# A change to a kernel

A Trainium2 kernel in raw Bass. Each change is traced through the code before it is run; then its result is given, and at the end why.

## The inputs

From the reference program:

~~~python
D_MODEL = 1024
BATCH = 1
SEQ = 256
DEPTH = 2
PLE_DIM = 256
ROPE_THETA = 10000.0
EPS = 1e-6
NEG_INF = -1e30
HEAD_DIM = 64
A_HEADS = 8
A_KV_GROUPS = 2
A_CMP_LEN = 32
A_CMP_STRIDE = 16
A_CMP_HIDDEN = 256
A_SEL_LEN = 64
A_TOPK = 16
A_WINDOW = 512
A_Q_CHUNK = 128
A_FORCE_BONUS = 1e4
B_HEADS = 8
B_KV_HEADS = 2
B_WINDOW = 128
B_BLOCK = 128
C_HEADS = 8
C_Q_RANK = 256
C_KV_RANK = 256
C_NOPE = 64
C_ROPE = 32
C_V = 64
C_Q_BLOCK = 128
D_FF = int(math.ceil(8 * D_MODEL / 3 / 256)) * 256
A_Q = A_HEADS * HEAD_DIM
A_KV = A_KV_GROUPS * HEAD_DIM
A_GATES = A_HEADS * 3
B_Q = B_HEADS * HEAD_DIM
B_KV = B_KV_HEADS * HEAD_DIM
IN_SIZES = (A_Q, A_KV, A_KV, A_KV, A_KV, A_KV, A_KV, A_GATES, B_Q, B_KV, B_KV, C_Q_RANK, C_KV_RANK, C_ROPE)
IN_COLS = sum(IN_SIZES)
A_OUT = A_HEADS * HEAD_DIM
B_OUT = B_HEADS * HEAD_DIM
C_OUT = C_HEADS * C_V
MEM_LEN = 256
CONV_WIDTH = 4
SSD_D_INNER = D_MODEL
SSD_HEAD_DIM = 64
SSD_HEADS = SSD_D_INNER // SSD_HEAD_DIM
SSD_GROUPS = 2
def setup_inputs(seed=0):
    out = dict(first_inputs(seed))
    for name, value in second_inputs(seed + 1).items():
        if name != "x":
            out[name + "_2"] = value
    return out
def setup_inputs(seed=0):
    import zlib
    import numpy as np
    out = dict(_drawn_inputs(seed))
    spreads = {}
    factors = {'a_cmp_pos_k': 5.27,
     'b_sinks': 5.005,
     'c_q_norm': 5.286,
     'c_kv_norm': 3.265,
     'ple_norm': 3.438,
     'norm_xattn_2': 8.0,
     'norm_mem_2': 8.0,
     'norm_ffn_2': 7.651,
     'norm_final_2': 8.698,
     'ssd_conv_b_2': 3.256,
     'ssd_norm_2': 4.419,
     'ml_conv_b_2': 4.407,
     'ml_i_bias_2': 64.0,
     'ml_norm_2': 7.428,
     'hgrn_lb_logits_2': 8.0,
     'hgrn_norm_2': 6.205}
    for name, (base, spread) in spreads.items():
        noise = np.random.default_rng([zlib.crc32(name.encode()), seed]).standard_normal(out[name].shape)
        drawn = base * np.exp(spread * noise) if base else spread * noise
        out[name] = __import__('jax').numpy.asarray(drawn.astype(out[name].dtype))
    for name, factor in factors.items():
        out[name] = (out[name] * factor).astype(out[name].dtype)
    return out
~~~

## The kernel

This version passes the check below. Parts that the changes do not touch are left out, as marked.

~~~python
from contextlib import ExitStack, contextmanager
import numpy as np
import concourse.bass as bass
from concourse import mybir
F32 = mybir.dt.float32
F32R = mybir.dt.float32r
I32 = mybir.dt.int32
U32 = mybir.dt.uint32
ALU = mybir.AluOpType
ACT = mybir.ActivationFunctionType
AX = mybir.AxisListType.X
P = 128
D = 1024
KT = D // P
T = 256
# ... lines 16 to 19 left out
HD = 64
BLK = 512
CHUNK_BLOCKS = 4
CHUNK = BLK * CHUNK_BLOCKS
ARENA = 28600
SLOTS = 8
N_CMP = (T - 32) // 16 + 1
# ... lines 27 to 29 left out
PE_HEADS, PE_KEYS, PE_TOP = 8, 128, 16
# ... lines 31 to 40 left out
    at, out = 0, {}
# ... lines 42 to 67 left out
def bc(ap, shape):
    return ap.to_broadcast(list(shape))
class Chain:
    def __init__(self, eng, sem):
        self.eng, self.sem, self.n = eng, sem, 0
    def note(self, ins):
        ins.then_inc(self.sem, 1)
        self.n += 1
    def sync(self):
        self.eng.wait_ge(self.sem, self.n)
# ... lines 78 to 85 left out
class Split:
    HIGH_SLOTS = 3
    def __init__(self, k, ph, start, without=0):
        self.k, self.ph = k, ph
        self.first, self.last = ph.first_chunk, k.next_chunk - without
        self.done = {"high": self.first, "low": self.first}
        self.high, self.end = k.at_parts(start, self.HIGH_SLOTS, CHUNK)
# ... lines 93 to 117 left out
    def low_for(self, dve, lin, n, ahead=2):
        for v in self.upto("low", lin, n, ahead):
            self.chunk_low(dve, v)
    def upto(self, part, lin, n, ahead):
        end = min(lin.chunk0 + -(-(n + 1) * lin.k // CHUNK_BLOCKS) + ahead, self.last)
# ... lines 123 to 129 left out
        self.whole, self.parts = whole, (high, low)
# ... lines 131 to 143 left out
    def sem(self, what):
        if what not in self.sems:
            self.sems[what] = self.kern.nc.alloc_semaphore(name=f"{self.name}_{what}_{self.kern.n_phases}")
        return self.sems[what]
# ... lines 148 to 157 left out
class Kernel:
# ... lines 159 to 174 left out
        self.ident = sb("ident", [P, P])
# ... lines 176 to 187 left out
        self.arena, self.arena_offset = sb_placed("arena", [P, ARENA])
        self.ring_low = [self.parts(f"ring_low{s}", ring_offset + s * CHUNK * 4, CHUNK)[:] for s in range(SLOTS)]
        self.hT_low = self.parts("hT_low", hT_offset, KT, T)[:]
        self.ps = stack.enter_context(nc.psum_tensor("ps", [P, 8, BLK], F32))
# ... lines 192 to 196 left out
    def at_parts(self, start, *shape):
        self.n_parts += 1
        end = start + int(np.prod(shape))
        assert end <= ARENA, (start, shape)
        return self.parts(f"parts{self.n_parts}", self.arena_offset + 4 * start, *shape)[:], end
    def at(self, start, *shape):
        n = int(np.prod(shape))
        assert start + n <= ARENA, (start, shape)
        view = self.arena[:, start:start + n]
        if len(shape) > 1:
            names = "abcde"[:len(shape)]
            view = view.rearrange(f"p ({' '.join(names)}) -> p {' '.join(names)}",
                                  **{c: s for c, s in zip(names[1:], shape[1:])})
        return view, -(-(start + n) // 8) * 8
    def p1(self, name, n=None):
        a, w = P1[name]
        v = self.par[:, a:a + w]
        return v if n is None else v.rearrange("p (a b) -> p a b", a=n)
# ... lines 215 to 242 left out
    def load_ahead(self, sp, ph, first=None, end=None):
        end = self.next_chunk if end is None else end
# ... lines 245 to 267 left out
    def linear_tok(self, pe, ph, lin, xT, widths=None, split=None, turned=None, between={}):
        for n in range(lin.n):
            self.linear_group(pe, ph, lin, xT, False, widths, split, n, turned, between)
    def linear_T(self, pe, ph, lin, xT, split=None, turned=None, between={}):
        for n in range(lin.n):
            self.linear_group(pe, ph, lin, xT, True, None, split, n, turned, between)
    def linear_group(self, pe, ph, lin, xT, feature_major, widths, split, n, turned=None, between={}):
# ... lines 275 to 278 left out
        for k in range(lin.k):
            if (n, k) in between:
                between[n, k](pe)
            if turned is not None and n == 0:
                pe.wait_ge(turned.split_ready, k + 1)
            block = n * lin.k + k
            v = lin.chunk0 + block // CHUNK_BLOCKS
            if split:
                if block % CHUNK_BLOCKS == 0:
                    pe.wait_ge(ph.sem("chunk_split"), v - split.first + 1)
# ... lines 289 to 301 left out
            else:
                width = widths[n] if widths else BLK
# ... lines 304 to 310 left out
    def linear_piece(self, pe, ph, lin, xT, split, n, ks, fs, turned, done):
# ... lines 312 to 316 left out
        for k in ks:
            if turned is not None:
                pe.wait_ge(turned.split_ready, k + 1)
            block = n * lin.k + k
            v = lin.chunk0 + block // CHUNK_BLOCKS
            pe.wait_ge(ph.sem("chunk_split"), v - split.first + 1)
# ... lines 323 to 332 left out
    def take(self, eng, ph, lin, n, release=True):
        g = lin.group0 + n
        eng.wait_ge(ph.sem("pair_done"), g + 1)
        block = n * lin.k + lin.k - 1
# ... lines 337 to 341 left out
        for _ in range(count):
            pe.matmul(self.ps[:, bank, 0:2 * P], self.ident[:], self.causal[:], start=True, stop=True)
    def transposes(self, pe, ph, name, groups, banks):
        for i, group in enumerate(groups):
            if i >= len(banks):
                pe.wait_ge(ph.sem(f"{name}_copied"), i - len(banks) + 1)
            for src, col in group:
                p, f = src.shape[0], int(np.prod(src.shape[1:]))
                last = pe.transpose(self.ps[0:f, banks[i % len(banks)], col:col + p], src, self.ident[0:p, 0:p])
            last.then_inc(ph.sem(f"{name}_turned"), 1)
    def turned(self, eng, ph, name, i, banks):
        eng.wait_ge(ph.sem(f"{name}_turned"), i + 1)
        return self.ps[:, banks[i % len(banks)], :]
    def root_table(self, act):
        act.activation(self.unit[:, 1:2], self.unit[:, 0:1], ACT.Sqrt)
    def rstd_vector_before(self, dve, ph, link, ss, ms, width, tag=""):
        ins = dve.tensor_scalar(ms, ss, 1.0 / width, EPS, ALU.mult, ALU.add)
        ins.then_inc(ph.sem("mean_ready" + tag), 1)
    def rstd_scalar(self, act, ph, link, ms, y, tag="", turn=1):
        act.wait_ge(ph.sem("mean_ready" + tag), turn)
        act.activation(y, ms, ACT.Sqrt).then_inc(ph.sem("rough_ready" + tag), 1)
    def rstd_vector_after(self, dve, ph, link, ms, y, t, tag="", turn=1):
        dve.wait_ge(ph.sem("rough_ready" + tag), turn)
# ... lines 365 to 369 left out
class Turned:
    def __init__(self, ph, sources, parts, diag=None, tag="mix_"):
        self.kern, self.sources, self.high, self.low, self.diag = ph.kern, sources, parts[0], parts[1], diag
        self.groups = len(sources) * KT // 2
        self.turned, self.high_ready, self.split_ready = (ph.sem(tag + what) for what in ("turned", "high_ready", "split_ready"))
        self.diag_ready = ph.sem(tag + "diag_ready") if diag is not None else None
    def bank(self, i):
        return self.kern.ps[:, 4 + i // 2 % 4, (i % 2) * T:(i % 2 + 1) * T]
    def turn(self, pe):
        if self.diag is not None:
            if self.tag == "norm_":
                self.kern.keep_busy(pe, 7, 6)
            pe.wait_ge(self.diag_ready, MT)
        for j in range(self.groups):
            if j >= 4:
                pe.wait_ge(self.split_ready, 2 * (j - 4) + 2)
            for i in (2 * j, 2 * j + 1):
                tile, f = self.sources[i // KT][0], i % KT
                for m in range(MT):
                    out, x = self.bank(i)[:, m * P:(m + 1) * P], tile[:, m, f * P:(f + 1) * P]
                    if self.diag is None:
                        last = pe.transpose(out, x, self.kern.ident[:])
                    else:
                        last = pe.matmul(out, x, self.diag[:, m, :], start=True, stop=True)
            last.then_inc(self.turned, 1)
    def make_high(self, act):
        for i in range(2 * self.groups):
            act.wait_ge(self.turned, i // 2 + 1)
            gain = self.sources[i // KT][1]
            act.activation(self.high[:, i, :], self.bank(i), ACT.Copy, scale=gain[:, i % KT:i % KT + 1]).then_inc(self.high_ready, 1)
# ... lines 400 to 405 left out
class Norm(Turned):
    def __init__(self, ph, x, gain, parts, diag, junk=None, tag="norm_", stat=0):
        super().__init__(ph, [(x, gain)], parts, diag[:, 0:MT * P].rearrange("p (m t) -> p m t", m=MT), tag)
        self.ph, self.x, self.tag = ph, x, tag
# ... lines 410 to 416 left out
    def statistics(self, dve, link):
# ... lines 418 to 421 left out
        for m in range(MT):
            dve.tensor_scalar(self.diag[:, m, :], self.kern.ident[:], self.y[:, m:m + 1], None, ALU.mult).then_inc(self.diag_ready, 1)
class LateNorm:
    HALF = KT // 2
    def __init__(self, ph, x, gain, parts, junk, tag, stat=0):
        self.ph, self.kern, self.x, self.gain, self.high, self.low, self.junk, self.tag = ph, ph.kern, x, gain, parts[0], parts[1], junk, tag
        self.ss, self.ms, self.y, self.t = (self.kern.stat[:, i, stat:stat + MT] for i in range(4))
        self.x_added, self.turned, self.high_ready, self.split_ready, self.squares_summed, self.root_ready = (
            ph.sem(tag + what) for what in ("x_added", "turned", "high_ready", "split_ready", "squares_summed", "root_ready"))
    def bank(self, i):
# ... lines 432 to 434 left out
    def turn(self, pe, half):
        pe.wait_ge(self.x_added, half + 1)
        for i in self.tiles(half):
            for m in range(MT):
                last = pe.transpose(self.bank(i)[:, m * P:(m + 1) * P], self.x[:, m, i * P:(i + 1) * P], self.kern.ident[:])
            if i % 2 == 1:
                last.then_inc(self.turned, 1)
    def make_high(self, act, half):
        for i in self.tiles(half):
            act.wait_ge(self.turned, i // 2 + 1)
            act.activation(self.high[:, i, :], self.bank(i), ACT.Copy, scale=self.gain[:, i:i + 1]).then_inc(self.high_ready, 1)
# ... lines 446 to 463 left out
        junk, _ = k.at(0, 2, D)
        with k.engines(ph) as block:
            @block.scalar
            def _(act):
                act.activation(junk[:, 0, :], k.x[:, 0, :], ACT.Square, accum_out=ss[:, 0:1]).then_inc(ph.sem("squares_summed"), 1)
                k.rstd_scalar(act, ph, None, ms, y)
            @block.vector
            def _(dve):
                link = Chain(dve, ph.sem("dve_chain"))
                link(dve.tensor_tensor_reduce(junk[:, 1, :], k.x[:, 1, :], k.x[:, 1, :], 1.0, 0.0, ALU.mult, ALU.add, ss[:, 1:2]))
                dve.wait_ge(ph.sem("squares_summed"), 1)
                k.rstd_vector_before(dve, ph, link, ss, ms, D)
                k.rstd_vector_after(dve, ph, link, ms, y, t)
                for m in range(MT):
                    dve.scalar_tensor_tensor(out=k.x[:, m, :], in0=k.x[:, m, :], scalar=y[:, m:m + 1], in1=k.gain_row[:],
                                             op0=ALU.mult, op1=ALU.mult)
def constants_phase(k):
    with k.phase("constants") as ph:
        pos, a = k.at(0, MT)
# ... lines 483 to 493 left out
            def _(sp):
                sp.dma_start(posi, k.dram["positions"]).then_inc(ph.sem("positions_loaded"), 16)
                sp.dma_start(freq, k.dram["freq"]).then_inc(ph.sem("freq_loaded"), 16)
                sp.dma_start(k.x[:], k.dram["x"]).then_inc(ph.sem("x_loaded"), 16)
                sp.dma_start(k.par[:], k.dram["params"][0]).then_inc(ph.sem("par_loaded"), 16)
                for s in range(SLOTS):
                    sp.dma_start(k.ring[:, s, :], k.dram["stream"][s]).then_inc(k.ring_full[s], 16)
                sp.wait_ge(ph.sem("x_loaded"), 16)
                sp.wait_ge(ph.sem("par_loaded"), 16)
            @block.gpsimd
            def _(pool):
                link = Chain(pool, ph.sem("pool_chain"))
                for tile, value in ((k.ident, 0.0), (k.ones, 1.0), (k.causal, 0.0), (k.band, 0.0),
                                    (k.cmp_mask, 0.0), (k.row_valid, 1.0), (k.upper, 1.0),
                                    (k.upper_add, 0.0), (k.chunk_upper, 1.0), (k.unit, 1.0)):
                    link.note(pool.memset(tile[:], value))
                link.sync()
                pool.sem_inc(ph.sem("unit_set"), 1)
                def select(tile, op, fill, base, pattern, channel):
                    link(pool.affine_select(out=tile, in_=tile, compare_op=op, fill=fill, base=base,
                                            pattern=pattern, channel_multiplier=channel))
                select(k.ident[:], ALU.not_equal, 1.0, 0, [[-1, P]], 1)
                select(k.causal[:], ALU.is_ge, NEG, P, [[-1, 2 * P]], 1)
                select(k.band[:], ALU.is_ge, NEG, P, [[-1, 2 * P]], 1)
                select(k.band[:], ALU.is_gt, NEG, 0, [[1, 2 * P]], -1)
                select(k.cmp_mask[:], ALU.is_ge, NEG, -31, [[P, MT], [-16, N_CMP]], 1)
                select(k.row_valid[:], ALU.is_ge, 0.0, -31, [[P, MT]], 1)
                select(k.upper[:], ALU.is_ge, 0.0, 0, [[1, P]], -1)
                select(k.upper_add[:], ALU.is_ge, NEG, 0, [[1, P]], -1)
                select(k.chunk_upper[:], ALU.is_ge, 0.0, 0, [[1, P]], -1)
                select(k.chunk_upper[:, HD:P], ALU.is_ge, 0.0, -HD, [[0, HD]], 1)
            @block.vector
            def _(dve):
                link = Chain(dve, ph.sem("dve_chain"))
                dve.wait_ge(ph.sem("positions_loaded"), 16)
                dve.wait_ge(ph.sem("freq_loaded"), 16)
                link(dve.tensor_copy(pos, posi))
                link(dve.tensor_tensor(ang, bc(pos.unsqueeze(2), [P, MT, 48]), bc(freq.unsqueeze(1), [P, MT, 48]), ALU.mult))
                link(dve.tensor_scalar(turns, ang, float(1 / (2 * np.pi)), None, ALU.mult))
                link(dve.tensor_copy(turnsi, turns))
                link(dve.tensor_copy(turns, turnsi))
                for part in two_pi:
                    link(dve.scalar_tensor_tensor(out=ang, in0=turns, scalar=-part, in1=ang, op0=ALU.mult, op1=ALU.add))
                for sign, op in ((-1.0, ALU.is_gt), (1.0, ALU.is_lt)):
                    link(dve.tensor_scalar(red, ang, float(-sign * np.pi), float(sign * 2 * np.pi), op, ALU.mult))
                    link(dve.tensor_tensor(ang, ang, red, ALU.add))
                pi = float(np.nextafter(np.float32(np.pi), np.float32(0)))
                link(dve.tensor_scalar(ang, ang, pi, -pi, ALU.min, ALU.max))
                link(dve.tensor_scalar(red, ang, -1.0, None, ALU.mult))
                link(dve.tensor_tensor(red, red, ang, ALU.max))
                link(dve.tensor_scalar(red, red, -1.0, float(np.pi / 2), ALU.mult, ALU.add))
                dve.sem_inc(ph.sem("angles_ready"), 1)
            @block.scalar
            def _(act):
                act.wait_ge(ph.sem("angles_ready"), 1)
                act.activation(k.rope[:, 0], red, ACT.Sin)
                act.activation(k.rope[:, 1], ang, ACT.Sin)
                act.wait_ge(ph.sem("unit_set"), 1)
                k.root_table(act)
def rotate(dve, link, x, out, cos, sin, t1, t2):
    _, mt, heads, width = x.shape
# ... lines 555 to 562 left out
    link.note(dve.tensor_tensor(out[:, :, :, 0:half], out[:, :, :, 0:half], t2, ALU.subtract))
    return dve.tensor_tensor(out[:, :, :, half:width], out[:, :, :, half:width], t1, ALU.add)
class Tiles1:
    def __init__(self, k):
        a = 0
        self.gT, a = k.at(a, 24, T)
        self.qaT, a = k.at(a, 4, T)
        self.qbT, a = k.at(a, 4, T)
        self.keysT, a = k.at(a, 3, T)
        self.kvcT, a = k.at(a, 2, T)
# ... lines 573 to 578 left out
        self.kcmpT, a = k.at(a, N_CMP)
        self.vcmp, a = k.at(a, 2, HD)
        self.vC, a = k.at(a, MT, 8, HD)
        self.oT_low, _ = k.at_parts(a, 3, 4, T)
        self.oT, a = k.at(a, 3, 4, T)
        shared = self.shared = a
        assert b <= shared
        self.rot, a = k.at(shared, MT, 3, 8, HD)
        self.kvc, a = k.at(a, MT, 2, P)
# ... lines 588 to 593 stand in the diff
        self.qC, a = k.at(latent, MT, 8, 96)
        self.kC, a = k.at(a, MT, 8, 96)
        self.cT, a = k.at(a, 4, T)
        self.cn, a = k.at(a, MT, 2, T)
# ... lines 598 to 607 stand in the diff
        self.nmax, a = k.at(a, 32, 4)
        self.merged_low, _ = k.at_parts(shared, KT, T)
        self.mergedT, a = k.at(shared, KT, T)
        self.tmp, a = k.at(a, 4, T)
        self.branch_end = a
        self.merged_high, _ = k.at_parts(0, KT, T)
        self.heads_high, b = k.at_parts(24 * T, 3, 4, T)
        assert b <= shared - 3 * 4 * T
def project_phase(k, z):
    with k.phase("project") as ph:
        lins = [ph.linear(n) for n in ("rot0", "rot1", "rot2", "values", "latents")]
        gates = ph.linear("gates")
        cos, sin = k.rope[:, 0, :, 0:32], k.rope[:, 1, :, 0:32]
        w_small = k.p1("w_small", KT)
# ... lines 622 to 627 stand in the diff
            def _(sp):
                k.load_ahead(sp, ph)
                if k.layer == 0:
                    sp.dma_start(k.gain_row[:], k.dram["gain_rows"][0]).then_inc(ph.sem("gain_loaded"), 16)
                    sp.wait_ge(ph.sem("gain_loaded"), 16)
            @block.tensor
            def _(pe):
                norm.turn(pe)
                for lin in lins:
                    k.linear_tok(pe, ph, lin, parts, split=split, turned=norm if lin is lins[0] else None)
                for m in range(MT):
                    for i, part in enumerate(parts):
                        for kt in range(KT):
# ... lines 641 to 654 stand in the diff
                norm.statistics(dve, link)
                split.first_low(dve, 1)
                norm.make_low(dve)
                for j in range(3):
                    split.low_for(dve, lins[j], 0)
                    pair, free = k.take(dve, ph, lins[j], 0)
                    x = pair.rearrange("p m (h d) -> p m h d", h=8)
                    if j == 1:
                        rotate(dve, link, x[:, :, 0:6, :], z.rot[:, :, 1, 0:6, :], cos, sin, z.t1[:, :, 0:6], z.t2[:, :, 0:6]
                               ).then_inc(ph.sem("keys_rotated"), 1)
                        dve.wait_ge(ph.sem("keys_rotated"), 1)
                        last = rotate(dve, link, x[:, :, 6:8, :], z.kvc[:, :, :, 0:HD], cos, sin,
                                      z.t1[:, :, 6:8], z.t2[:, :, 6:8])
                    else:
                        last = rotate(dve, link, x, z.rot[:, :, j], cos, sin, z.t1, z.t2)
# ... lines 670 to 686 stand in the diff
                norm.squares(act)
                split.first_high(act, 1)
                norm.make_high(act)
# ... lines 690 to 702 left out
                for n in range(gates.n):
                    split.high_for(act, gates, n)
                    pair, free = k.take(act, ph, gates, n)
                    act.activation(z.gT[:, 4 * n:4 * n + 4, :].rearrange("p a t -> p (a t)"),
                                   pair.rearrange("p a b -> p (a b)"), ACT.Sigmoid).then_inc(free, 1)
def latent_phase(k, z):
    with k.phase("latent") as ph:
        w1, qup, kvup = ph.linear("cmp_w1", grouped=False), ph.linear("q_up"), ph.linear("kv_up")
# ... lines 711 to 717 stand in the diff
        with k.engines(ph) as block:
# ... lines 719 to 728 stand in the diff
                for m in range(MT):
                    for j in range(2):
                        link(act.activation(z.cn[:, m, j], z.cqkv[:, m, j], ACT.Square,
# ... lines 732 to 749 left out
                        link(act.activation(z.vC[:, m, 4 * n:4 * n + 4, :], x[:, m, :, HD:P], ACT.Copy))
                    act.sem_inc(free, 1)
                act.sem_inc(ph.sem("keys_up"), 1)
# ... lines 753 to 767 stand in the diff
                dve.tensor_tensor(z.cn, z.cqkv, bc(y2.unsqueeze(3), [P, MT, 2, T]), ALU.mult).then_inc(ph.sem("latents_normed"), 1)
                for i in range(2):
                    bank = k.turned(dve, ph, "latents", i, [4, 5])
                    gain = k.p1(("cq_norm", "ckv_norm")[i])
                    dve.tensor_tensor(z.cT[:, 2 * i:2 * i + 2, :], bank.rearrange("p (a t) -> p a t", a=2),
                                      bc(gain.unsqueeze(2), [P, 2, T]), ALU.mult).then_inc(ph.sem("latents_turned_gained"), 1)
                dve.wait_ge(ph.sem("hidden_done"), 1)
                link(dve.tensor_copy(hid, k.ps[0:n4, 6, 0:T]))
# ... lines 776 to 781 left out
                dve.tensor_copy(z.hidT.rearrange("p j a n -> p (j a n)"), k.ps[:, 7, 0:2 * n4]).then_inc(ph.sem("hidden_ready"), 1)
                kpe = z.small[:, :, 0:32].unsqueeze(2)
                rotate(dve, link, kpe, z.kpr.unsqueeze(2), cos, sin, z.t3[:, :, 0:1], z.t4[:, :, 0:1]).then_inc(ph.sem("kpe_rotated"), 1)
                dve.wait_ge(ph.sem("kpe_rotated"), 1)
                link(dve.tensor_copy(z.kC[:, :, :, HD:96], bc(z.kpr.unsqueeze(2), [P, MT, 8, 32])))
# ... lines 787 to 789 left out
                c, s = bc(cos.unsqueeze(2), shape), bc(sin.unsqueeze(2), shape)
                link.note(dve.tensor_tensor(z.t3, x1, s, ALU.mult))
                link(dve.tensor_tensor(z.t4, x2, s, ALU.mult))
                link.note(dve.tensor_tensor(x1, x1, c, ALU.mult))
                link(dve.tensor_tensor(x2, x2, c, ALU.mult))
                link.note(dve.tensor_tensor(x1, x1, z.t4, ALU.subtract))
# ... lines 796 to 798 left out
                link(dve.tensor_copy(z.kcmpT, k.ps[:, 4, 0:N_CMP]))
                link(dve.tensor_copy(z.vcmp[0:N_CMP], k.ps[0:N_CMP, 5, 0:P].rearrange("p (a b) -> p a b", a=2)))
                dve.sem_inc(ph.sem("compressed_copied"), 1)
                for i in range(8):
                    bank = k.turned(dve, ph, "c", i, [4, 5])
                    dst = (z.qcT if i < 4 else z.kcT)[0:96, 2 * (i % 4):2 * (i % 4) + 2, :]
# ... lines 805 to 812 stand in the diff
                        k.wait_chunk(pe, v)
                    last = pe.matmul(k.ps[0:n4, 6, 0:T], z.win[:, step, :], k.ring[:, v % SLOTS, (step % 8) * T:(step % 8 + 1) * T],
                                     start=(step == 0), stop=(step == 31))
# ... lines 816 to 819 left out
                jobs = [[(z.cn[:, m, j, i * P:(i + 1) * P], i * T + m * P) for i in range(2) for m in range(MT)] for j in range(2)]
                k.transposes(pe, ph, "latents", jobs, [4, 5])
# ... lines 822 to 825 left out
                for j in range(2):
                    last = pe.transpose(k.ps[:, 7, j * n4:(j + 1) * n4], hid[:, j * P:(j + 1) * P], k.ident[0:n4, 0:n4])
# ... lines 828 to 830 left out
                for g in range(2):
                    for j in range(2):
                        pe.matmul(k.ps[HD * g:HD * g + HD, 4, 0:N_CMP], w2k[:, j, :], z.hidT[:, j, g, :],
                                  start=(j == 0), stop=(j == 1))
                for g in range(2):
                    for j in range(2):
                        last = pe.matmul(k.ps[0:N_CMP, 5, g * HD:(g + 1) * HD], z.hidT[:, j, 2 + g, :],
# ... lines 838 to 841 left out
                jobs = [[(src[:, m, 2 * j + i, :], i * T + m * P) for i in range(2) for m in range(MT)]
# ... lines 843 to 850 left out
        self.mask, self.coef, self.sink, self.add = mask, coef, sink, add
# ... lines 852 to 858 left out
def attention_phase(k, name, batches, probs, probsT, sums, nmax, out_banks):
    nb = len(batches)
    with k.phase(name) as ph:
# ... lines 862 to 865 left out
        with k.engines(ph) as block:
            @block.tensor
            def _(pe):
# ... lines 869 to 877 left out
                def turn(b):
                    bt = batches[b]
                    pe.wait_ge(ph.sem("probs_scaled"), b + 1)
                    if b >= 1:
                        pe.wait_ge(ph.sem("probs_turned_copied"), b)
                    for i, (k0, n) in enumerate(bt.key_tiles):
                        for h in range(4):
                            last = pe.transpose(k.ps[0:n, 4 + i, h * P:(h + 1) * P], probs[:, b % 3, h, k0:k0 + n], k.ident[:])
                    last.then_inc(ph.sem("probs_turned"), 1)
# ... lines 887 to 909 left out
            def _(dve):
                link = Chain(dve, ph.sem("dve_chain"))
                def mask(b):
# ... lines 913 to 926 left out
                    else:
                        if bt.mask is not None:
                            ins = dve.scalar_tensor_tensor(out=p, in0=s, scalar=bt.scale, in1=bc(bt.mask.unsqueeze(1), [P, 4, bt.n_keys]),
# ... lines 930 to 944 left out
                def scale(b):
# ... lines 946 to 954 left out
                    dve.tensor_tensor(p, p, bc(s.unsqueeze(2), [P, 4, bt.n_keys]), ALU.mult).then_inc(ph.sem("probs_scaled"), 1)
                def out(b):
# ... lines 957 to 959 left out
                    if bt.add:
                        dve.wait_ge(ph.sem("out_copied"), b)
                        ins = dve.tensor_tensor(bt.out, o, bt.out, ALU.add)
# ... lines 963 to 1009 left out
def back_phase(k, z):
    with k.phase("back") as ph:
# ... lines 1012 to 1014 left out
        g, _ = k.at(a, MT, D)
# ... lines 1016 to 1018 left out
        p_low, _ = k.at_parts(z.shared, 2, T)
# ... lines 1020 to 1022 left out
        split = Split(k, ph, z.branch_end)
# ... lines 1024 to 1030 left out
        parts = (high, k.hT_low)
# ... lines 1032 to 1035 left out
        with k.engines(ph) as block:
            @block.sync
            def _(sp):
                k.load_ahead(sp, ph, end=ffn_in.chunk0)
                sp.wait_ge(ph.sem("merged_split"), 2)
                sp.wait_ge(ph.sem("pair_done"), w_out.group0 + 2)
                sp.dma_start(pT, k.dram["pT"][k.layer]
                             ).then_inc(ph.sem("p_loaded"), 16)
                k.load_ahead(sp, ph, ffn_in.chunk0, gate.chunk0)
                sp.wait_ge(gate_norm.split_ready, KT)
                sp.dma_start(k.par[:], k.dram["params"][k.layer + 1]
                             ).then_inc(ph.sem("par_loaded"), 16)
                k.load_ahead(sp, ph, gate.chunk0)
                sp.wait_ge(ph.sem("par_loaded"), 16)
# ... lines 1050 to 1122 left out
            def _(dve):
# ... lines 1124 to 1147 left out
                for i, lin in enumerate(lins):
                    for n in range(2):
# ... lines 1150 to 1152 left out
                        gates = z.gT[:, KT * i + 4 * n:KT * i + 4 * n + 4, :]
                        part = z.mergedT[:, 4 * n:4 * n + 4, :]
                        to = part if i == 0 else z.tmp
                        dve.tensor_tensor(to, x, gates, ALU.mult).then_inc(free, 1)
# ... lines 1157 to 1170 left out
                for m in range(MT):
                    dve.tensor_scalar(diag[:, m, :], k.ident[:], norm.y[:, m:m + 1], None, ALU.mult).then_inc(ph.sem("diag_ready"), 1)
# ... lines 1173 to 1252 left out
        h_high, _ = k.at_parts(a, KT, T)
# ... lines 1254 to 1270 left out
        self.split = a
def even_mixer_phase(k, z):
    with k.phase("even_mixer") as ph:
        lx, lm, lz, lo = (ph.linear(n) for n in ("xbc", "xm", "ssd_z", "og"))
        G = 2
# ... lines 1276 to 1284 left out
        jobs = [[(z.xcT[:, 4 * j + i, m * P:(m + 1) * P], i * P) for i in range(4)] for m in range(MT) for j in range(2)]
        jobs.append([(z.xcT[:, KT + g, 0:P], g * P) for g in range(G)])
        steps = [(c, g) for c in range(MT) for g in range(G)]
# ... lines 1288 to 1290 left out
        parts = z.h_parts
        split = Split(k, ph, z.split)
        norm = Norm(ph, k.x, k.p2("norm_mix"), parts, z.og[:, 0, :])
        with k.engines(ph) as block:
            @block.sync
            def _(sp):
                k.load_ahead(sp, ph)
            @block.tensor
            def _(pe):
                def rows(s):
# ... lines 1301 to 1366 left out
            def _(pool):
                pool.memset(z.xbcT[:, :, 0:3], 0.0).then_inc(ph.sem("padded"), 1)
                pool.memset(z.xmT[:, :, 0:3], 0.0).then_inc(ph.sem("padded"), 1)
            @block.scalar
            def _(act):
# ... lines 1372 to 1426 left out
                for i in range(4):
                    bank = k.turned(act, ph, "x", i, [6, 7])
# ... lines 1429 to 1431 left out
                bank = k.turned(act, ph, "x", 4, [6, 7])
                act.activation(z.bmat.rearrange("p a b -> p (a b)"), bank[:, 0:G * P], ACT.Copy).then_inc(ph.sem("x_copied"), 1)
# ... lines 1434 to 1451 left out
            def _(dve):
# ... lines 1453 to 1463 left out
                def mask(s):
# ... lines 1465 to 1468 left out
                    rows = flat(6).rearrange("p (h l) -> p h l", l=P)
# ... lines 1470 to 1520 left out
                dve.tensor_tensor(late, z.xs[:, 0], bc(z.dend.unsqueeze(2), [P, 16, HD]), ALU.mult).then_inc(ph.sem("late_ready"), 1)
# ... lines 1522 to 1553 left out
def mlstm_phase(k, z):
    with k.phase("mlstm") as ph:
        H, DH = 4, 256
# ... lines 1557 to 1575 left out
        with k.engines(ph) as block:
            @block.sync
            def _(sp):
                k.load_ahead(sp, ph)
            @block.scalar
            def _(act):
# ... lines 1582 to 1586 left out
                for i in range(4):
                    act.wait_ge(ph.sem("qk_done"), i + 1)
                    dst = (qT if i < 2 else kT)[:, 4 * (i % 2):4 * (i % 2) + 4, :].rearrange("p a t -> p (a t)")
# ... lines 1590 to 1617 left out
            def _(pool):
                pool.memset(v[:, :, :, DH:DH + 1], 1.0).then_inc(ph.sem("ones_column"), 1)
            @block.vector
            def _(dve):
# ... lines 1622 to 1636 left out
                rows = [k.ps[:, 4 + c, :].rearrange("p (h s) -> p h s", h=H) for c in range(MT)]
# ... lines 1638 to 1696 left out
                heads = z.yb.rearrange("p m (h d) -> p m h d", h=H)
                link(dve.tensor_tensor(heads, heads, bc(y.rearrange("p (m h) -> p m h", m=MT).unsqueeze(3), [P, MT, H, DH]), ALU.mult))
            @block.tensor
            def _(pe):
# ... lines 1701 to 1758 left out
                for i in range(2 * H):
# ... lines 1760 to 1766 left out
                    pe.transpose(k.ps[:, 6, 0:P], qk[:, i % 2], k.ident[:]).then_inc(ph.sem("qk_turned"), 1)
# ... lines 1768 to 1778 left out
        mix_low, _ = k.at_parts(at, KT * len(sources), T)
        mix_high, a = k.at_parts(spare, KT * len(sources), T)
        split = Split(k, ph, a)
# ... lines 1782 to 1784 left out
            def _(sp):
                k.load_ahead(sp, ph)
            @block.tensor
            def _(pe):
                mix.turn(pe)
                k.linear_tok(pe, ph, lin, (mix_high, mix_low), split=split, turned=mix)
            @block.scalar
            def _(act):
                split.first_high(act, 1)
                mix.make_high(act)
                split.high_for(act, lin, 1)
                k.root_table(act)
            @block.vector
            def _(dve):
                split.first_low(dve, 1)
                mix.make_low(dve)
                add_to_x(k, dve, ph, lin, split)
# ... lines 1802 to 1810 left out
        self.kd, _ = k.at(a, MT, 8, P)
        self.fT, a = k.at(a, KT, T)
        self.state, _ = k.at(a, 3, 8, P)
# ... lines 1814 to 1823 left out
        self.split = a
def odd_mixer_phase(k, z):
    with k.phase("odd_mixer") as ph:
# ... lines 1827 to 1829 left out
        parts = z.h_parts
        split = Split(k, ph, z.split)
# ... lines 1832 to 1838 left out
        end = bc(gc[:, :, HD - 1:HD], [P, 32, HD])
# ... lines 1840 to 1842 left out
        jobs = [[(z.e1[:, 4 * j + i, m * P:(m + 1) * P], i * P) for i in range(4)] for m in range(MT) for j in range(2)]
        LOCAL, CARRIED = (6, 0, 2), (4, 6, 0)
        with k.engines(ph) as block:
            @block.sync
            def _(sp):
                k.load_ahead(sp, ph)
            @block.tensor
            def _(pe):
# ... lines 1851 to 1876 left out
                for c in range(3):
                    rows, m = slice(HD * (c % 2), HD * (c % 2) + HD), c // 2
# ... lines 1879 to 1893 left out
            def _(pool):
                link = Chain(pool, ph.sem("pool_chain"))
                link(pool.memset(z.reset, 1.0))
                link(pool.memset(z.reset.rearrange("p (c l) -> p c l", l=HD)[:, :, 0:1], 0.0))
                pool.sem_inc(ph.sem("reset_ready"), 1)
            @block.scalar
            def _(act):
# ... lines 1901 to 1946 left out
                for i in range(4):
                    bank = k.turned(act, ph, "kd", i, [4, 5])
# ... lines 1949 to 1966 left out
            def _(dve):
# ... lines 1968 to 1986 left out
                def carry(c):
                    dve.wait_ge(ph.sem("carried_done"), c)
                    rows = slice(HD * (c % 2), HD * (c % 2) + HD)
                    o = z.y[rows, c // 2, :]
                    link(dve.tensor_tensor(o, flat(CARRIED[c - 1])[rows, :], o, ALU.add))
                def finish(m):
                    k.rstd_vector_after(dve, ph, link, ms[:, m], y[:, m], t[:, m], turn=m + 1)
                    heads = z.y[:, m, :].rearrange("p (h d) -> p h d", h=8)
# ... lines 1995 to 2056 left out
def cross_attention(k, layer):
# ... lines 2058 to 2063 left out
    x_high, _ = k.at_parts(a, KT, T)
    o_high, a = k.at_parts(a, KT, T)
    spare, _ = k.at(a, 3 * D)
# ... lines 2067 to 2072 left out
    bank = lambda m: 4 + 2 * m
    flat = lambda m: k.ps[:, bank(m):bank(m) + 2, :].rearrange("p a b -> p (a b)")
    with k.phase("xa") as ph:
        lq, lk, lv, lo = (ph.linear(n) for n in ("xa_q", "xa_k", "xa_v", "xa_o"))
        split = Split(k, ph, a)
# ... lines 2078 to 2080 left out
        with k.engines(ph) as block:
            @block.sync
            def _(sp):
                sp.dma_start(memory, k.dram["mem"]).then_inc(ph.sem("mem_loaded"), 16)
                k.load_ahead(sp, ph)
            @block.tensor
            def _(pe):
# ... lines 2088 to 2093 left out
                def turn(m):
                    pe.wait_ge(ph.sem("probs_scaled"), m + 1)
                    for i in range(2):
                        for h in range(4):
                            last = pe.transpose(k.ps[:, bank(m) + i, h * P:(h + 1) * P], probs[:, m, h, i * P:(i + 1) * P], k.ident[:])
                    last.then_inc(ph.sem("probs_turned"), 1)
# ... lines 2100 to 2107 left out
                def outputs(n):
                    pair = (lo.group0 + n) % 2
                    pe.wait_ge(ph.sem(f"pair_free{pair}"), (lo.group0 + n) // 2)
                    for m in range(MT):
                        pe.wait_ge(ph.sem("out_split"), m + 1)
                        toks = slice(m * P, (m + 1) * P)
                        for kt in range(KT):
                            block_at = n * KT + kt
                            chunk = lo.chunk0 + block_at // CHUNK_BLOCKS
                            pe.wait_ge(ph.sem("chunk_split"), chunk - split.first + 1)
# ... lines 2118 to 2225 left out
        self.gates, a = k.at(a, MT * SLOTS_PER_TOKEN)
# ... lines 2227 to 2245 left out
        self.rows, a = k.at(a, 4, 2 * D)
# ... lines 2247 to 2250 left out
        for values, to, at in jobs:
            link.note(dve.max(to[:, 0:8], values))
        link.sync()
        for values, to, at in jobs:
            link.note(dve.max_index(at[:, 0:8], to[:, 0:8], values))
        link.sync()
        for values, to, at in jobs:
            link.note(dve.match_replace(values, to[:, 0:8], values, -3e38))
        link.sync()
        for values, to, at in jobs:
            link.note(dve.max(to[:, 8:16], values))
        link.sync()
        for values, to, at in jobs:
# ... lines 2264 to 2276 left out
        width = n * PE_TOP
# ... lines 2278 to 2286 left out
        width = n * PE_TOP
# ... lines 2288 to 2297 left out
        link(dve.scalar_tensor_tensor(out=self.index[:, slots], in0=self.part[:, 0, 0:n * PE_TOP], scalar=float(PE_KEYS),
                                      in1=self.part[:, 1, 0:n * PE_TOP], op0=ALU.mult, op1=ALU.add))
# ... lines 2300 to 2335 left out
def peer(k, layer):
# ... lines 2337 to 2339 left out
    dots, acts, diag, gates, staged = z.dots, z.acts, z.diag, z.gates, k.stage_index
    half = GROUPS // MT
    with k.phase("peer") as ph:
        lq = ph.linear("peer_q")
        split = Split(k, ph, z.split_start)
        first = ph.first_chunk
        slot = [(first + c) % SLOTS for c in range(8)]
        norm = Norm(ph, k.x, k.p2("norm_ffn"), (z.x_high, k.hT_low), z.rows[:, 0, :])
        rows = [z.rows[:, r, :] for r in range(4)] + [k.ring[:, slot[c], :] for c in range(8)]
        late, _ = k.at(z.late_start, 4, 2 * D)
# ... lines 2350 to 2352 left out
        with k.engines(ph) as block:
            @block.sync
            def _(sp):
# ... lines 2356 to 2365 left out
                if first + SLOTS < CHUNKS_2:
                    for s in range((GROUPS - 1) * PER_GROUP, GROUPS * PER_GROUP):
                        row = row_of[s]
                        sp.wait_ge(k.gathered[row], 16 * (layer + 1) * row_of.count(row))
# ... lines 2370 to 2617 left out
                def _(sp):
                    sp.dma_start(dram["out"], k.x[:]).then_inc(ph.sem("stored"), 16)
                    sp.wait_ge(ph.sem("stored"), 16)
# ... lines 2621 to 2636 left out
def paired(w, width=HD):
# ... lines 2638 to 2649 left out
    parts = [chunked(paired(cut["q"])), chunked(cat("ks", "kw", "bk", "kc")), chunked(paired(cut["bq"])),
             chunked(cat("vc", "vs", "vw", "bv")), chunked(cat("cq", "ckv")), chunked(a["w_branch_gate"][i]), w1,
             chunked(a["c_w_q_up"][i]), chunked(a["c_w_kv_up"][i])]
# ... lines 2653 to 2657 left out
    pos = np.concatenate([a["a_cmp_pos_k"][i].T, a["a_cmp_pos_v"][i].T])
# ... lines 2659 to 2671 left out
    parts = ([chunked(xbc), chunked(xm), chunked(z), chunked(og), in_pairs(a["ml_wq_2"][0]), in_pairs(a["ml_wk_2"][0]),
              in_pairs(a["ml_wv_2"][0]), chunked(a["ev_w_out_2"][0])] + attend(0)
             + [chunked(f), chunked(q), chunked(v), chunked(g), chunked(a["od_w_out_2"][0])] + attend(1) + subkeys)
# ... lines 2675 to 2694 left out
    parts = [c for chunks, _ in layers for c in chunks]
# ... lines 2696 to 2715 left out
~~~

## The check

Each version is built for the chip and then run in the instruction-level simulator with its race detector on. The run must end, and the outputs must be finite and agree with the reference within bounds. A version can fail by a data race, a semaphore race, a deadlock, NaN or inf, wrong values, a read of memory that it has not written, or a refusal by the build. The simulator fills memory that was never written with NaN and refuses most reads of bytes that still belong to an earlier tile. The race detector takes semaphore waits and drains, with what follows from them, as order. Queue order serves between TensorE's matmuls and transposes, except in the row-tile case below; on another engine it does not order a compute instruction's write after an earlier compute instruction's read, whatever the distance. It also counts as data races, when nothing orders them, two engines on one PSUM bank and 32-partition quadrant, reads included; two matmuls from different row tiles of one tiling mode into one bank and quadrant; and two Pool instructions in which different Q7 cores both read or both write the same 16 partitions, the cores being counted from each operand's start partition. A wait on an engine's compute instruction covers its earlier compute instructions. Most reads of SBUF or PSUM bytes last written under another tensor's name are refused, padding included.

## Change 1, to the kernel above

~~~diff
--- before.py
+++ after.py
@@ -588,6 +588,7 @@
         self.t1, a = k.at(a, MT, 8, 32)
         self.t2, a = k.at(a, MT, 8, 32)
         self.project_end = a
+        self.win, _ = k.at(ARENA - 32 * 4 * N_CMP, 32, 4 * N_CMP)
         self.qcT, a = k.at(shared, 8, T)
         self.kcT, a = k.at(a, 8, T)
         latent = a
@@ -598,10 +599,10 @@
         self.t3, a = k.at(a, MT, 8, 16)
         self.t4, a = k.at(a, MT, 8, 16)
         self.kpr, a = k.at(a, MT, 32)
-        self.win, a = k.at(a, 32, 4 * N_CMP)
         self.hid, a = k.at(a, T)
         self.hid2, a = k.at(a, T)
         self.hidT, a = k.at(a, 2, 4, N_CMP)
+        assert a <= ARENA - 32 * 4 * N_CMP
         self.probs, a = k.at(latent, 3, 4, T)
         self.probsT, a = k.at(a, 2, 2, 4, P)
         self.sum, a = k.at(a, 32, 4)
@@ -622,6 +623,9 @@
         small_ps = k.ps[:, 4:6, 0:56]
         parts = (z.x_high, z.x_low)
         split = Split(k, ph, z.project_end)
+        assert split.end <= ARENA - 32 * 4 * N_CMP
+        pos = k.p1("posT")
+        n4 = 4 * N_CMP
         norm = Norm(ph, k.x, k.p1("mix_norm"), parts, z.rot[:, 0].rearrange("p j h d -> p (j h d)"))
         with k.engines(ph) as block:
             @block.sync
@@ -641,14 +645,26 @@
                             last = pe.matmul(small_ps[:, m, :], part[:, kt, m * P:(m + 1) * P].bitcast(F32), w_small[:, kt, :],
                                              start=(i == 0 and kt == 0), stop=(i == 1 and kt == KT - 1))
                 last.then_inc(ph.sem("small_done"), 1)
-                k.linear_T(pe, ph, gates, parts, split)
-                pe.wait_ge(ph.sem("rotated"), 3)
                 rot = z.rot
                 jobs = [[(rot[:, m, j, 2 * (first + i):2 * (first + i) + 2, :].rearrange("p a b -> p (a b)"), i * T + m * P)
                          for i in range(2) for m in range(MT)] for j, first in ((0, 0), (0, 2), (1, 0), (2, 0), (2, 2))]
                 jobs.append([(rot[:, m, 1, 4:6, :].rearrange("p a b -> p (a b)"), m * P) for m in range(MT)])
                 jobs.append([(z.kvc[:, m, g, :], g * T + m * P) for g in range(2) for m in range(MT)])
-                k.transposes(pe, ph, "heads", jobs, [6, 7])
+                def turn_heads(first, count):
+                    def turn(pe):
+                        pe.wait_ge(ph.sem("rotated"), 3)
+                        for i in range(first, first + count):
+                            if i >= 2:
+                                pe.wait_ge(ph.sem("heads_copied"), i - 1)
+                            for src, col in jobs[i]:
+                                last = pe.transpose(k.ps[:, 6 + i % 2, col:col + P], src, k.ident[:])
+                            last.then_inc(ph.sem("heads_turned"), 1)
+                    return turn
+                k.linear_T(pe, ph, gates, parts, split, between={(1 + n, 0): turn_heads(2 * n, min(2, 7 - 2 * n)) for n in range(4)})
+            @block.gpsimd
+            def _(pool):
+                pool.memset(z.win[0:HD, :, 2 * N_CMP:n4], 0.0).then_inc(ph.sem("windows_padded"), 1)
+                pool.memset(z.win[HD:P, :, 0:2 * N_CMP], 0.0).then_inc(ph.sem("windows_padded"), 1)
             @block.vector
             def _(dve):
                 link = Chain(dve, ph.sem("dve_chain"))
@@ -670,17 +686,28 @@
                     last.then_inc(free, 1)
                     dve.wait_ge(free, (lins[j].group0 + 2) // 2)
                     dve.sem_inc(ph.sem("rotated"), 1)
-                split.low_for(dve, gates, gates.n - 1)
+                split.low_for(dve, gates, 0)
                 dve.wait_ge(ph.sem("small_gates"), 1)
                 for m in range(MT):
                     link(dve.tensor_scalar(z.sgate[:, m, 0:8], z.sgate[:, m, 0:8], k.row_valid[:, m:m + 1], None, ALU.mult))
-                for i in range(7):
-                    bank = k.turned(dve, ph, "heads", i, [6, 7])
-                    dst = [z.qaT[:, 0:2], z.qaT[:, 2:4], z.keysT[:, 0:2], z.qbT[:, 0:2], z.qbT[:, 2:4],
-                           z.keysT[:, 2:3], z.kvcT][i]
-                    n = T if i == 5 else 2 * T
-                    dve.tensor_copy(dst.rearrange("p a t -> p (a t)"), bank[:, 0:n]
-                                    ).then_inc(ph.sem("heads_copied"), 1)
+                for n in range(1, gates.n):
+                    split.low_for(dve, gates, n)
+                    for i in range(2 * (n - 1), min(2 * n, 7)):
+                        bank = k.turned(dve, ph, "heads", i, [6, 7])
+                        dst = [z.qaT[:, 0:2], z.qaT[:, 2:4], z.keysT[:, 0:2], z.qbT[:, 0:2], z.qbT[:, 2:4],
+                               z.keysT[:, 2:3], z.kvcT][i]
+                        width = T if i == 5 else 2 * T
+                        dve.tensor_copy(dst.rearrange("p a t -> p (a t)"), bank[:, 0:width]
+                                        ).then_inc(ph.sem("heads_copied"), 1)
+                dve.wait_ge(ph.sem("heads_copied"), 7)
+                dve.wait_ge(ph.sem("windows_padded"), 2)
+                for g in range(2):
+                    steps = z.kvcT[:, g, :].rearrange("p (n s) -> p s n", s=16)
+                    for a in range(2):
+                        for kv in range(2):
+                            rows, at = slice(HD * kv, HD * kv + HD), (2 * kv + g) * N_CMP
+                            dve.tensor_tensor(z.win[rows, 16 * a:16 * a + 16, at:at + N_CMP], steps[rows, :, a:a + N_CMP],
+                                              bc(pos[rows, 16 * a:16 * a + 16].unsqueeze(2), [HD, 16, N_CMP]), ALU.add)
             @block.scalar
             def _(act):
                 link = Chain(act, ph.sem("act_chain"))
@@ -711,7 +738,6 @@
         cos, sin = k.rope[:, 0, :, 32:48], k.rope[:, 1, :, 32:48]
         ss, ms, y, t = (k.stat[:, i, 0:4] for i in range(4))
         ss2, ms2, y2, t2 = (k.stat[:, i, 0:4].rearrange("p (a b) -> p a b", a=MT) for i in range(4))
-        pos = k.p1("posT")
         w2k, w2v = k.p1("w2k", 2), k.p1("w2v", 2)
         n4 = 4 * N_CMP
         hid, hid2 = z.hid[0:n4], z.hid2[0:n4]
@@ -719,10 +745,6 @@
             @block.sync
             def _(sp):
                 k.load_ahead(sp, ph)
-            @block.gpsimd
-            def _(pool):
-                pool.memset(z.win[0:HD, :, 2 * N_CMP:n4], 0.0).then_inc(ph.sem("windows_padded"), 1)
-                pool.memset(z.win[HD:P, :, 0:2 * N_CMP], 0.0).then_inc(ph.sem("windows_padded"), 1)
             @block.scalar
             def _(act):
                 link = Chain(act, ph.sem("act_chain"))
@@ -753,15 +775,6 @@
             @block.vector
             def _(dve):
                 link = Chain(dve, ph.sem("dve_chain"))
-                for g in range(2):
-                    steps = z.kvcT[:, g, :].rearrange("p (n s) -> p s n", s=16)
-                    for a in range(2):
-                        for kv in range(2):
-                            rows, at = slice(HD * kv, HD * kv + HD), (2 * kv + g) * N_CMP
-                            link.note(dve.tensor_tensor(z.win[rows, 16 * a:16 * a + 16, at:at + N_CMP], steps[rows, :, a:a + N_CMP],
-                                                        bc(pos[rows, 16 * a:16 * a + 16].unsqueeze(2), [HD, 16, N_CMP]), ALU.add))
-                link.sync()
-                dve.sem_inc(ph.sem("windows_ready"), 1)
                 dve.wait_ge(ph.sem("squares_summed"), 1)
                 k.rstd_vector_before(dve, ph, link, ss, ms, T)
                 k.rstd_vector_after(dve, ph, link, ms, y, t)
@@ -805,8 +818,6 @@
                     dve.tensor_copy(dst.rearrange("p a t -> p (a t)"), bank[0:96, :]).then_inc(ph.sem("c_copied"), 1)
             @block.tensor
             def _(pe):
-                pe.wait_ge(ph.sem("windows_ready"), 1)
-                pe.wait_ge(ph.sem("windows_padded"), 2)
                 for step in range(32):
                     v = w1.chunk0 + step // 8
                     if step % 8 == 0:
~~~

### Trace

1. The diff, in order.
 - Tiles1: `win` moves from the latent area to `ARENA - 32 * 4 * N_CMP`; a new assert bounds the latent area below it.
 - project, head: an assert on `split.end`, plus `pos` and `n4`.
 - project, tensor: seven head transposes (banks 6, 7; `heads_turned`, `heads_copied`, `rotated`) move from after the gates to between gate groups.
 - project, gpsimd: a new block with the two `win` memsets (`windows_padded`).
 - project, vector: low splits and head copies interleave; the window adds follow.
 - latent: `pos`, the gpsimd block, the adds and the PE waits on `windows_ready` and `windows_padded` go.

2. Space. N_CMP = (256-32)//16+1 = 15, so `win` is 32·60 = 1920 words at 26680..28600. From `shared`, project uses rot 3072, kvc 512, t1 512 and t2 512, ending at shared+4608. The split adds 3·2048, so `split.end` = shared+10752. The latent area without `win` is 4096+3072+2048+512+64+512+120 = 10424. The asserts need shared ≤ 15928. The visible tiles before `shared` are 6144+1024+1024+768+512+16+128+1024+3072 = 13712; lines 573 to 578 are left out. The small tiles named elsewhere (56·2, about 24·2, cqkv 1024) would give about 14896. The total cannot be formed exactly, and nothing printed shows a refusal.

3. Gate groups. `gT` has 24 feature tiles and ACT writes four per group, so gates.n = 6. The `between` keys are (1,0), (2,0), (3,0), (4,0) with (first, count) = (0,2), (2,2), (4,2), (6,1): seven jobs, each once. `linear_T` hands `between` to `linear_group`, which calls it before the k = 0 matmul of that group. The DVE ranges are n=1: 0,1; n=2: 2,3; n=3: 4,5; n=4: 6; n=5: range(8,7), empty. The two sides agree.

4. Can PE and DVE wait on each other? A gate group uses 8 blocks, two chunks. `low_for(gates, 0)` ends at g0+2+2, so chunks g0..g0+3 are split before any copy. There are three high slots, so high of g0+3 can need PE to finish g0, which is in group 0 and depends on no head copy. At group 1 PE waits `rotated` ≥ 3, which DVE raised before the gates, issues jobs 0 and 1 without a copy wait, then uses g0+2 and g0+3.
 DVE at n=1 splits g0+4 and g0+5; their high slots need g0+1 and g0+2, the latter in group 1, already startable. It then copies jobs 0 and 1. PE at group 2 waits `heads_copied` ≥ 1 and ≥ 2, which those copies supply.
 At group 4, job 6 waits ≥ 5; DVE at n=3 has raised 6 after splitting up to g0+9, whose high slot needs g0+6 in group 3. DVE at n=4 splits g0+10 and g0+11, needing g0+8 at most, in group 4, then copies job 6. At n=5 `end` is capped by `self.last`.
 ACT's `high_for` body is left out. Even if it prepared high parts only after `take(gates, n-1)`, that take needs group n-1, and group n-1 needs only earlier copies. No cycle appears.

5. Does a transpose overwrite a bank in use? Gates use the pair banks, the small projection banks 4 and 5, heads 6 and 7. `Norm.turn` also used 4..7; before `rotated` reaches 3, lins[0] was multiplied under `split_ready` for every k, so those reads are over. Job 2 reuses bank 6 after `heads_copied` ≥ 1, which is the copy of job 0; job 3 reuses bank 7 after ≥ 2. DVE reads `banks[i % 2]` after `heads_turned` ≥ i+1. The Trainium skill says a start flag clears bits of one bank only, so gate accumulations keep theirs.

6. Who writes the upper half of `kvc` before job 6? DVE rotates only columns 0:HD; the "vc" half comes from the values group, taken on ACT in left-out lines, and `rotated` does not cover it. Groups 0..4 are the five lins and gates start at group 5. Gate group 0 is on pair 1 and needs both group 1 and group 3 (values) freed; group 4 of gates needs still more. That pair wait on PE precedes job 6, so the ACT copy is ordered.

7. Do the early copies destroy operands of the remaining gate matmuls? `qaT`, `qbT`, `keysT`, `kvcT` are now written while PE still reads `z.x_high` and `z.x_low`, placed in the left-out lines. `assert b <= shared` implies the parts lie below `shared`; two of 2048 words total 4096, and kcmpT, vcmp, vC, oT total 4240, a fit with tiles that are written only after project. The tiles at issue come earlier in the layout and are bumped through `a`. No printed line overlaps them with the parts.

8. `win` contents and names. Memsets write rows 0:64 columns 30:60 and rows 64:128 columns 0:30. Adds with kv=0 write columns 0:15 and 15:30 on rows 0:64; kv=1 writes 30:45 and 45:60 on rows 64:128; a=0 and 1 cover steps 0..31. Every element is written under the arena name, whatever the region held before. The adds read `kvcT` after `heads_copied` ≥ 7, which also covers same-engine visibility. Both inputs start on the same partition, 0 or 64. `pos` is in `par`, already used for `w_small`.

9. Does the project split or another tile touch 26680 upward meanwhile? The high slots end at or below it by the assert; the norm's `diag` is in `rot`. Pool memsets race with nothing printed there.

10. The removed waits in latent. PE reads `win` with no semaphore, and the adds carry no increment. The phase end must order them. `constants_phase` writes `k.rope` by ACT without any increment and project's DVE reads it unguarded, so the phase end does order unsignalled writes. Memsets were waited for by DVE through `windows_padded` ≥ 2 from a single engine. Latent's chain begins at 0, and `rstd_vector_before` does not need the removed sync. Nothing printed in latent uses `pos` any longer.

11. Weighing. The riskiest new access is PE reading `win` in latent after its waits are removed, closed by the phase boundary shown to order `k.rope`. Next are the early head copies against the gate operands, where the layout is only partly printed. The semaphore counts and the slot recursion close. The forecast is a pass.

Verdict before the run: it passes the check (chance of passing: 86 in 100).

### Result

The version passed the check. It also gave the right result on a Trainium2 chip.

## Why change 1 passed

A near version failed with a data race:

~~~text
RaceCondition: Single-core race (core 0)
READ(arena) without proper synchronization with prior op WRITE(arena) which is Pool instruction #26, but this READ is only synchronized with Pool instructions through #25.
Prior Instruction I-1196 :  PL Memset out=[dt.float32@arena_set+26710:[[28600, 64], [60, 32], [1, 30]]] mode=Const constant=0  update:S[project_windows_padded_1]++1
Current Instruction I-1643 :  PE Matmult wait:S[ring_full6]>=48 out=[dt.float32@ps_set+3072:[[4096, 60], [1, 256]]] in=[dt.float32@ring_set+12288:[[16384, 128], [1, 256]], dt.float32@arena_set+26680:[[28600, 128], [1, 60]]] start_tensor_calc=True stop_tensor_calc=False tile_size=(128, 64) tile_position=(0, 0) 
~~~

From that version to this one:

~~~diff
--- before.py
+++ after.py
@@ -701,4 +701,5 @@
                                         ).then_inc(ph.sem("heads_copied"), 1)
                 dve.wait_ge(ph.sem("heads_copied"), 7)
+                dve.wait_ge(ph.sem("windows_padded"), 2)
                 for g in range(2):
                     steps = z.kvcT[:, g, :].rearrange("p (n s) -> p s n", s=16)
~~~

The place most easily broken is the handover of `z.win` to latent's PE. Change 1 removes `pe.wait_ge(ph.sem("windows_ready"), 1)` and `pe.wait_ge(ph.sem("windows_padded"), 2)`, so latent's matmul on `z.win[:, step, :]` has no wait of its own on the Pool memsets.

The line that keeps it right is `dve.wait_ge(ph.sem("windows_padded"), 2)` in project. Both memsets increment that semaphore, so DVE passes only after both, and what follows DVE into the next phase carries that order to PE.

The near version lacks only this line. Its message names I-1196, a Memset at 26710 = 26680 + 30 over 64 partitions: `z.win[0:HD, :, 2 * N_CMP:n4]`. The reader is I-1643, a Matmult reading 60 columns at 26680. PE is ordered with Pool only through #25, while the memset is #26. So the phase end alone did not order this memset. That rule comes from the message; the phase-end lines are left out.

The memsets and the DVE adds touch disjoint elements, so the wait serves the handover to PE. The adds, unlike the memsets, carry no increment; the phase end likely orders them, as it must the final norm's unsignalled DVE write of `k.x`. The version ran correctly on the chip.

The trace in hindsight. Step 10 decided it, with a partly wrong cause. Its "so the phase end does order unsignalled writes" is false as a general claim: in the near version the phase end left Pool #26 unordered with PE, and that memset even carried an increment nobody waited on. ACT's `k.rope` says nothing for Pool. It does not single out the phase end for ACT either: a wait on an engine's compute instruction covers its earlier compute instructions, and project's DVE likely waits on ACT's `rough_ready` in `norm.statistics` before it rotates, so "unguarded" is not shown. Step 10 does name the DVE wait on `windows_padded` ≥ 2, but not as the deciding line.

Step 11's "closed by the phase boundary" is false for the memsets; project's DVE wait, followed by the boundary, closes them.

The counts in steps 3, 4 and 8 recount correctly. Steps 2, 4, 6 and 7 rested partly on left-out lines (layout, `high_for`, ACT's copy into `kvc`). The pass settles that space sufficed, and that no hang or race arose there in the run.

To carry over. When a Pool write and its reader are split across two phases of this kernel, look for a wait on the Pool semaphore by an engine that carries the order onward; evidence that the phase end orders ACT's writes does not cover Pool's.
